# A change to a kernel

A Trainium2 kernel in raw Bass. Each change is traced through the code before it is run; then its result is given, and at the end why.

## The inputs

From the reference program:

~~~python
D_MODEL = 1024
BATCH = 1
SEQ = 512
DEPTH = 1
MEM_LEN = 256
D_MIX = D_MODEL
HEAD_DIM = 64
SG_WIDTH = D_MIX // 2
SG_GROUPS = SG_WIDTH // HEAD_DIM
SG_CHUNK = 128
NSA_WIDTH = D_MIX - SG_WIDTH
NSA_HEADS = NSA_WIDTH // HEAD_DIM
NSA_KV_HEADS = 2
NSA_GROUP = NSA_HEADS // NSA_KV_HEADS
KV_WIDTH = NSA_KV_HEADS * HEAD_DIM
N_BRANCH = 3
CMP_BLOCK = 32
CMP_STRIDE = 16
CMP_HIDDEN = 256
SLC_BLOCK = 64
SLC_TOPK = 16
WINDOW = 512
Q_BLOCK = 128
FORCE_SCORE = 1e4
IN_COLS = 2 * SG_WIDTH + NSA_WIDTH + 6 * KV_WIDTH + NSA_HEADS * N_BRANCH
MEM_HEADS = 4
MEM_HEAD_DIM = 128
D_FF = 4 * D_MODEL
EPS = 1e-6
DEPTH_2 = 2
CTX_LEN = 256
GRID_W = 64
BLOCK = 128
WINDOW_2 = 128
ROPE_BASE = 10000.0
NEG_INF = -1e30
H_A = 8
HKV_A = 2
G_A = H_A // HKV_A
HD_A = 64
SCALE_A = HD_A ** -0.5
H_B = 8
Q_LORA = 384
KV_LORA = 256
NOPE_B = 64
ROPE_B = 32
V_B = 64
SCALE_B = (NOPE_B + ROPE_B) ** -0.5
W_C = 512
CONV_K = 3
W_BRANCH = 512
D_IN = sum(IN_SIZES)
_drawn_inputs = setup_inputs
def setup_inputs(seed=0):
    out = dict(first_inputs(seed))
    for name, value in second_inputs(seed + 1).items():
        if name != "x":
            out[name + "_2"] = value
    return out
def setup_inputs(seed=0):
    import zlib
    import numpy as np
    out = dict(_drawn_inputs(seed))
    spreads = {}
    factors = {'sg_ln_g': 3.626,
     'sg_ln_b': 8.0,
     'q_norm_g': 4.827,
     'k_norm_g': 4.498,
     'cmp_b1': 4.65,
     'cmp_b2': 2.822,
     'norm_mem_g': 8.0,
     'mem_kv_norm_g': 8.0,
     'mem_q_norm_g': 8.0,
     'mem_k_norm_g': 8.0,
     'ctx_2': 3.513,
     'b_mod_2': 5.667,
     'g_post_2': 4.857,
     'sink_2': 8.0,
     'g_qa_2': 8.0,
     'w_qb_2': 3.324,
     'g_kva_2': 8.0}
    for name, (base, spread) in spreads.items():
        noise = np.random.default_rng([zlib.crc32(name.encode()), seed]).standard_normal(out[name].shape)
        drawn = base * np.exp(spread * noise) if base else spread * noise
        out[name] = jnp.asarray(drawn.astype(out[name].dtype))
    for name, factor in factors.items():
        out[name] = (out[name] * factor).astype(out[name].dtype)
    return out
~~~

## The kernel

This version passes the check below. Parts that the changes do not touch are left out, as marked.

~~~python
from contextlib import ExitStack
from dataclasses import dataclass
from typing import Any, Callable
import numpy as np
import concourse.bass as bass
from concourse import mybir
F32 = mybir.dt.float32
F32R = mybir.dt.float32r
BF16 = mybir.dt.bfloat16
ACT = mybir.ActivationFunctionType
ALU = mybir.AluOpType
AX = mybir.AxisListType
# ... lines 13 to 17 left out
NW = 3
NH = 2
# ... lines 20 to 23 left out
SHARED = {
    "once_v": ("set", "vec", "cb", "sk", "kcraw", "pos", "wt", "kraw", "vv", "kk", "gtp", "gt", "gq", "qraw", "fbc", "fb",
               "cmpb", "kcn", "vcm", "vsum", "vmean", "vc", "lnrec", "vls", "vln", "sgs", "am", "ccz", "cca", "cc", "gq2",
# ... lines 27 to 42 left out
    def done(self, name, *key):
        assert (name, *key) not in self.table, (name, key)
        home = HOME.get(name, name)
        self.count[home] = self.count.get(home, 0) + 1
        self.table[(name, *key)] = self.count[home]
        return self.sem(home), 1
# ... lines 49 to 52 left out
    def at(self, name, *key):
        return self.sem(HOME.get(name, name)), self.known[(name, *key)] if self.known else 1
class Ring:
    def __init__(self, n, known):
        self.order, self.free, self.where, self.known = list(range(n)), [()] * (n + 1), {}, known
    def take(self, key, *freed):
# ... lines 59 to 62 left out
        before, self.free[i] = self.free[i], freed
        return i, before
# ... lines 65 to 70 left out
class Block:
# ... lines 72 to 82 left out
    u0: int = 0
    units: int = 0
    def of(self, W):
# ... lines 86 to 89 left out
class Unit:
    n: int
    b: Block
    kind: str
# ... lines 94 to 96 left out
    before: Any
def unit_plan(blocks):
    units, homes, made, phases = [], [], {}, []
    owner, order, half, at, open_ = [(0, None)] * 8, 0, 0, 0, False
    for b in blocks:
        if b.ring:
# ... lines 103 to 105 left out
            b.u0 = len(units)
            if b.ring == "sums":
                forms = (("R", 0, 128), ("T2", 0, 0), ("T1", 0, 0), ("T3", 0, 0), ("R", 4, 128), ("R", 4, 0), ("T4", 0, 0))
            else:
                forms = [("R", k, c) for c in (0, 128) for k in range(0, b.kt, 4)]
            for kind, k, c in forms:
                u = Unit(len(units), b, kind, k, c, at % 8, owner[at % 8][1])
# ... lines 113 to 117 left out
            for j in range(2):
                made[b.name, 2 * b.part + j] = (("made", b.name, 2 * b.part + j) if b.ring == "sums" else
                                                ("prod", b.u0 + (j + 1) * len(forms) // 2 - 1))
            phases[-1][1] = len(units)
        elif b.split:
# ... lines 123 to 131 left out
    rows, at = {}, [0, 0, 0]
# ... lines 133 to 191 left out
def weight_blocks(I, C):
# ... lines 193 to 197 left out
    def cut(name, src, part=None, kt=8, ring=""):
# ... lines 199 to 215 left out
    W = I["w_in"][0]
# ... lines 217 to 248 left out
    at = 12
# ... lines 250 to 262 left out
    for l in range(2):
        W = I["w_in_2"][l]
# ... lines 265 to 287 left out
        cut(f"cc{l}", W[:, 2976:3488], ring="sums")
        cut(f"uc{l}", W[:, 3488:4000], ring="sums")
        cut(f"bc{l}", W[:, 2464:2976], ring="sums")
# ... lines 291 to 307 left out
def build(nc, I, C, out, known):
    ctx = ExitStack()
    with ctx:
        marks = Marks(nc, ctx, known and known["marks"])
        done, landed, at = marks.done, marks.landed, marks.at
# ... lines 313 to 317 left out
        ring_units, homes, made, phases = unit_plan(blocks)
        of = {}
        for b in blocks:
            of.setdefault(b.name, []).append(b)
        lead, s = {}, 1
        for i, b in enumerate(blocks):
            lead[i] = []
            while s < len(split) and split[s].n <= i + NW - (not b.split) and not any(x.split or x.ring for x in blocks[i + 1:split[s].n]):
                lead[i].append(s)
                s += 1
        def sb(name, *shape, dt=F32, scope=ctx):
            return scope.enter_context(nc.sbuf_tensor(name, list(shape), dt))
# ... lines 330 to 332 left out
        WB = [sb(f"WB{i}", 128, 8, 256) for i in range(NW)]
        WH = [sb(f"WH{i}", 128, 8, 256, dt=F32R) for i in range(NH)]
        with ExitStack() as sk:
            WT = [sb(f"WT{i}", 128, 8, 256, scope=sk) for i in range(NH)]
# ... lines 337 to 354 left out
        XD = nc.dram_tensor("xd", (128, 8 * NT), F32, kind="Internal").ap().rearrange("p (f t) -> p f t", t=NT)
# ... lines 356 to 444 left out
        def place(W, u):
            return W[u.slot // 4][:, 2 * (u.slot % 4):2 * (u.slot % 4) + 2, :].rearrange("p a (b c) -> p (a b) c", c=128)
        def quarter(b, k, c):
            return WB[b.n % NW][:, k:k + 4, c:c + 128]
        def banks(name, p, h):
            one, two = P(name, 2 * p + 1), P(name, 2 * p)
            return one[:, 0:h], one[:, 512:512 + h], two[:, 0:h], two[:, 512:512 + h]
        def in_sums(name):
            return of[name][0].ring == "sums"
# ... lines 454 to 467 left out
        def steps_of(name, part, tick):
            b = of[name][part]
            for i in range(b.units):
                tick(b.u0 + i)
# ... lines 472 to 628 left out
        def tensor_program(pe):
            def slot(key, *freed):
                i, before = ps.take(key if isinstance(key, tuple) else (key,), *freed)
                for m in before:
# ... lines 633 to 637 left out
            def unit_of(n):
                pe.wait_ge(*at("wul", n))
                return place(WH, ring_units[n]), place(WL, ring_units[n])
            def plain(name, part, x, n, freed, ready=None):
                b = of[name][part]
                for c in range(2):
                    j = 2 * part + c
                    D = slot((name, j), *freed(j))
                    for i in range(b.kt // 4):
                        u = b.u0 + c * (b.kt // 4) + i
# ... lines 648 to 660 left out
            def sums(name, part, h, freed, ready=None):
                b = of[name][part]
# ... lines 663 to 669 left out
                def product(i, D, x, add=False, needs=None):
                    wh, wl = unit_of(b.u0 + i)
# ... lines 672 to 678 left out
                    t.then_inc(*done("prod", b.u0 + i))
# ... lines 680 to 689 left out
            def loaded(b):
                pe.wait_ge(*at(f"w{b.n % NW}", b.n))
                return WB[b.n % NW]
            def linear(name, x, width, freed, ready=None, parts=None, pace=0, after=None, cut=0):
                for b in of[name] if parts is None else [of[name][p] for p in parts]:
# ... lines 695 to 720 left out
            def linear_pair(name, x, n, freed, ready):
                b = of[name][0]
# ... lines 723 to 922 left out
            def mod_step(i):
# ... lines 924 to 926 left out
                b = of["mod"][i]
                D = slot(("mod", i), ("modr", i))
                W = loaded(b)
                if i == 0:
                    pe.wait_ge(*at("cc"))
# ... lines 932 to 950 left out
            R = loaded(of["misc"][0])
# ... lines 952 to 962 left out
            R = loaded(of["sgw"][0])
            for h in range(2):
                D = slot(("sgw", h), ("wt", h))
# ... lines 966 to 979 left out
            for b in of["v"]:
                drain(linear_tok(b, hx(NX), lambda k: [], 4, ("vt", b.part)))
            def hidden(kv):
                D = slot(("cmph", kv), ("hpre", kv))
                pe.wait_ge(*at("fb", kv))
                for u in range(2):
                    W = loaded(of[f"cw{kv}"][u])
# ... lines 987 to 990 left out
            def second(kv):
# ... lines 992 to 1001 left out
                W = loaded(of[f"cx{kv}"][0])
# ... lines 1003 to 1026 left out
            pe.wait_ge(*at("wt", 1))
# ... lines 1028 to 1048 left out
            def aside():
                yield from paced_norm("am", 4, 512)
                R = loaded(of["mem"][0]).rearrange("p (a b) c -> p a (b c)", a=2)
# ... lines 1052 to 1057 left out
                for b in of["mv"]:
# ... lines 1059 to 1077 left out
            def ctx_in():
                R = loaded(of["ctx"][0]).rearrange("p (a b) c -> p a (b c)", a=2)
# ... lines 1080 to 1088 left out
            def mod_next():
# ... lines 1090 to 1092 left out
                elif i is not None:
# ... lines 1094 to 1104 left out
            for l in range(2):
# ... lines 1106 to 1125 left out
                for half in range(2):
                    ps.order = [0, 1, 2, 3]
                    b = of[f"wqb{l}"][half]
                    wh, wl = (b.of(w) for w in whole(b))
# ... lines 1130 to 1143 left out
                    b = of[f"wkvb{l}"][half]
                    wh, wl = (b.of(w) for w in whole(b))
# ... lines 1146 to 1198 left out
                    if i % 2 and i > 1:
                        turn_tile(i // 2 - 1)
                attend(att[f"a{l}"], values())
                merge(0)
                for name in ("cc", "uc", "bc"):
                    x_blocks(f"{name}{l}", (0, 1), lambda j: [(f"{name}_", l, j)])
                merge(2)
                linear_pair(f"o{l}", hx(nt), nt, lambda j: [("ot_a", l, j)], lambda k: [("ml_d" if k % 2 else "ml_p", l, k)])
                drain(linear(f"o{l}", hx(nt), nt, lambda j: [("ot_a", l, j)], parts=[1, 2, 3]))
                N = f"o{l}"
                if l == 1:
                    sum_columns_late(N, 8, nt, ("on", l, 7))
                    spread_columns(N, nt)
                else:
                    D = slot(("norm", N), ("on", l, 7))
                    pe.wait_ge(*at("nadd", N, 6))
                    add_columns(D, 0, nt, RB[rb[N]], True, False)
                    E = slot(("norm", "h1"), ("hn", "h1x", 7), ("hn", "h1c", 7))
                    pe.wait_ge(*at("nadd", "oo", 6))
                    add_columns(E, 0, nt, AC[1], True, False)
                    pe.wait_ge(*at("cross", 6, "sum"))
                    add_columns(E, 6, nt, AC[0], False, False)
                    pe.wait_ge(*at("sq", N, 7))
                    add_columns(D, 0, nt, SA[sa[N, 7]], False, True).then_inc(*done("nsum", N))
                    pe.wait_ge(*at("cross", 7))
                    add_columns(E, 6, nt, SD[sd["cross", 7]], False, True)
                    pe.wait_ge(*at("sq", "oo", 7))
                    add_columns(E, 0, nt, SA[sa["oo", 7]], False, True).then_inc(*done("nsum", "h1"))
                    spread_columns(N, nt)
                    spread_columns("h1", nt)
            for h in range(2):
                for i in range(4):
                    D = slot(("out", h, i), ("out_a" if i % 2 or h == 0 else "out_d", h, i))
                    for f in range(4):
                        if i == 0:
                            pe.wait_ge(*at("xt_d" if f == 3 else "xt_p", 1, 4 * h + f))
                        t = pe.transpose(D[:, f * 128:(f + 1) * 128], XTc[:, 4 * h + f, i * 128:(i + 1) * 128], cm("ident"))
                    t.then_inc(*done("tr", "out", h, i))
        def scalar_program(act):
            def taken(ring, bufs, key, *freed):
                i, before = ring.take(key, *freed)
                for m in before:
                    act.wait_ge(*at(*m))
                return bufs[i]
            def split_hi(s):
                b = split[s]
                if homes[s][1]:
                    act.wait_ge(*at(*homes[s][1]))
                act.wait_ge(*at(f"w{b.n % NW}", b.n))
                act.activation(b.of(WH[homes[s][0]]), b.of(WB[b.n % NW]), ACT.Copy).then_inc(*done("wh", s))
            def unit_hi(n):
# ... lines 1250 to 1262 stand in the diff
            run, hi_at = [0], [0]
            def his(n):
                while hi_at[0] < min(n, phases[run[0]][1]):
                    unit_hi(hi_at[0])
                    hi_at[0] += 1
            def tick(n):
                his(n + 6)
            joined = []
            def sums_of(name, part, h):
                n = of[name][part].u0
                tick(n)
                if joined:
                    act.wait_ge(*at(*joined[-1]))
                joined.append(made[name, 2 * part + 1])
                act.wait_ge(*at("prod", n))
                act.activation(U2[:, 0:h], banks(name, part, h)[0], ACT.Copy).then_inc(*done("u1", name, part))
                yield
                for i in range(1, 7):
                    tick(n + i)
                    yield
            def sum_high(l, b, i, h):
                for g in range(2):
                    act.wait_ge(*at("sum", l, b, i, g))
                    act.activation(SH[i, g][:, :, 0:h], SF[i, g][:, :, 0:h], ACT.Copy).then_inc(*done("sumh", l, b, i, g))
            def begin(name, part=0):
                for s in lead[of[name][part].n]:
                    split_hi(s)
            def sq(N, f, src, ready, freed=None, k1=128, last=None):
                n = src.shape[-1]
                if N in ("x", "bt", "mq1") and f == 0:
                    D = RB[rb.pin(N, 2)[0]]
                elif f == 0 and freed is not None:
                    D = taken(rb, RB, N, freed)
                elif f == last:
                    D = taken(sa, SA, (N, f), freed)
                else:
                    D = taken(sa, SA, (N, f), ("nadd", N, f))
                act.wait_ge(*at(*ready))
                act.activation(D[0:k1, 0:n], src, ACT.Square).then_inc(*done("sq", N, f))
            def root(N, n, size, freed=None):
                w = n // 128
                D = RS[:, rs.pin(N, 4)[0], :] if N == "x" else taken(rs, [RS[:, i, :] for i in range(4)], N, ("nbc", N))
                act.wait_ge(*at("nsum", N))
                act.activation(D[:, 0:w], P("norm", N)[:, 0:w], ACT.Sqrt, bias=EP[:, 0:1], scale=1.0 / size).then_inc(*done("nroot", N))
            def root_wide(N, n, size):
                act.wait_ge(*at("nsum", N))
                act.activation(RB[rb[N]][:, 0:n], P("norm", N)[:, 0:n], ACT.Sqrt, bias=EP[:, 0:1], scale=1.0 / size).then_inc(*done("nroot", N))
            def hi(N, f, dst, shift=None):
                n = dst.shape[-1]
                act.wait_ge(*at("hn", N, f))
                src = SD[sd["hn", N, f]][:, 0:n]
# ... lines 1314 to 1496 left out
            D = taken(sa, SA, "cc", ("cc",))
# ... lines 1498 to 1613 left out
            for l in range(2):
# ... lines 1615 to 1813 left out
                def weights():
                    for name in ("cc", "uc", "bc"):
                        for p in range(2):
                            yield from sums_of(f"{name}{l}", p, nt // 2)
                def outputs():
                    for j in range(4):
                        for _ in range(6 if j % 2 == 0 else 1):
                            yield
                        act.wait_ge(*at(*made[f"cc{l}", j]))
                        for src, o, n, s_ in pieces(f"cc{l}", j, segs[l], nt):
                            t = act.activation(ZP[:, j, o + 1 + 2 * s_:o + 1 + 2 * s_ + n], src, ACT.Copy)
                        t.then_inc(*done("cc_", l, j))
                together(weights(), outputs())
                merge(2)
                m_high(6)
                m_high(7)
                act.wait_ge(*at("ml_p", l, 6))
                act.wait_ge(*at("ml_d", l, 7))
                act.dma_start(XTc[:, :, :], XD[:, :, :]).then_inc(*landed("unspill", l + 1))
                N = f"o{l}"
                act.activation(TL[:, :], EP[:, :], ACT.Sqrt)
                for j in range(8):
                    if j % 2 == 0:
                        begin(f"o{l}", j // 2)
                    act.wait_ge(*at("lin", N, j))
                    D = taken(rb, RB, N, ("nsum", N)) if j == 0 else taken(sa, SA, (N, j), ("nsum", N) if j == 7 else ("nadd", N, j))
                    act.activation(D[:, 0:nt], P(N, j)[:, 0:nt], ACT.Square, scale=0.5).then_inc(*done("sq", N, j))
                    for o, n, s_ in segs[l]:
                        t = act.activation(OT[:, j, o:o + n], P(N, j)[:, o:o + n], ACT.Copy, scale=GM[:, l, 1, j, s_:s_ + 1])
                    t.then_inc(*done("ot_a", l, j))
                    if l == 0:
                        D = AC[1] if j == 0 else taken(sa, SA, ("oo", j), ("nsum", "h1") if j == 7 else ("nadd", "oo", j))
                        act.wait_ge(*at("ot_a", l, j))
                        act.activation(D[:, 0:nt], OT[:, j, 0:nt], ACT.Square).then_inc(*done("sq", "oo", j))
                root(N, nt, 1024)
                if l == 0:
                    D = taken(rs, [RS[:, i, :] for i in range(4)], "h1", ("nbc", "h1"))
                    act.wait_ge(*at("uv", 3))
                    act.activation(D[:, 0:6], D[:, 0:6], ACT.Sqrt, bias=EP[:, 0:1], scale=1.0 / 1024).then_inc(*done("nroot", "h1"))
            for h in range(2):
                for i in range(4):
                    if i % 2 or h == 0:
                        act.wait_ge(*at("tr", "out", h, i))
                        act.activation(ot[:, i, h * 512:(h + 1) * 512], P("out", h, i)[:, 0:512], ACT.Copy).then_inc(*done("out_a", h, i))
        def vector_program(dve):
            def taken(key, *freed):
                i, before = sd.take(key, *freed)
                for m in before:
                    dve.wait_ge(*at(*m))
                return SD[i]
            def begin(name, part=0):
                for s in lead[of[name][part].n]:
                    split_lo(s)
            def split_lo(s):
                b = split[s]
                dve.wait_ge(*at("wh", s))
                i = homes[s][0]
                dve.tensor_tensor(b.of(WL[i]), b.of(WB[b.n % NW]), b.of(WH[i]).bitcast(F32), ALU.subtract).then_inc(*done("wl", s))
            def unit_sum(n):
                u = ring_units[n]
                b = u.b
                if u.kind == "T2":
# ... lines 1876 to 1891 stand in the diff
                dve.wait_ge(*at("wuh", n))
                dve.tensor_tensor(place(WL, u), src, place(WH, u).bitcast(F32), ALU.subtract).then_inc(*done("wul", n))
            run, sum_at, lo_at = [0], [0], [0]
            def los(n):
                while sum_at[0] < min(n + 2, phases[run[0]][1]):
                    unit_sum(sum_at[0])
                    sum_at[0] += 1
                while lo_at[0] < min(n, phases[run[0]][1]):
                    unit_lo(lo_at[0])
                    lo_at[0] += 1
            def tick(n):
                los(n + 5)
            def sums_of(name, part, h):
                a, d, c, bb = banks(name, part, h)
                n = of[name][part].u0
                v5 = quarter(of[name][part], 0, 128)[:, 0:h // 128, :]
                def wide(ap):
                    return ap.rearrange("p (k c) -> p k c", c=128)
                tick(n)
                yield
                tick(n + 1)
                dve.wait_ge(*at("prod", n + 1))
                dve.wait_ge(*at("u1", name, part))
                dve.tensor_tensor(U2[:, 0:h], U2[:, 0:h], bb, ALU.add).then_inc(*done("u2", name, part))
                yield
                tick(n + 2)
                dve.wait_ge(*at("prod", n + 2))
                dve.wait_ge(*at("u2", name, part))
                dve.tensor_tensor(v5, wide(U2[:, 0:h]), wide(c), ALU.add).then_inc(*done("v5", name, part))
                yield
                tick(n + 3)
                dve.wait_ge(*at("prod", n + 3))
                dve.wait_ge(*at("v5", name, part))
                dve.tensor_tensor(wide(bb), v5, wide(d), ALU.add).then_inc(*done("c22", name, part))
                yield
                tick(n + 4)
                yield
                tick(n + 5)
                dve.wait_ge(*at("prod", n + 5))
                dve.tensor_tensor(c, U2[:, 0:h], c, ALU.add).then_inc(*done(*made[name, 2 * part]))
                yield
                tick(n + 6)
                dve.wait_ge(*at("prod", n + 6))
                dve.tensor_tensor(d, U2[:, 0:h], d, ALU.add).then_inc(*done(*made[name, 2 * part + 1]))
                yield
            def whole_quarter(dst, k0, e, g, h, key):
                k = slice(k0 + 2 * g, k0 + 2 * g + 2)
                dve.tensor_tensor(dst, HH[:, k, e * h:(e + 1) * h].bitcast(F32), HL[:, k, e * h:(e + 1) * h].bitcast(F32), ALU.add
                                  ).then_inc(*done("quarter", *key, g))
            def sum_low(l, b, i, h):
                for g in range(2):
                    dve.wait_ge(*at("sumh", l, b, i, g))
                    dve.tensor_tensor(SL[i, g][:, :, 0:h], SF[i, g][:, :, 0:h], SH[i, g][:, :, 0:h].bitcast(F32), ALU.subtract
# ... lines 1945 to 1951 left out
            def low_half(N, f, lo, hi, shift=None):
# ... lines 1953 to 1955 left out
                if shift is None:
                    t = dve.tensor_tensor(lo, src, hi.bitcast(F32), ALU.subtract)
                else:
                    t = dve.scalar_tensor_tensor(lo, src, shift, hi.bitcast(F32), ALU.add, ALU.subtract)
# ... lines 1960 to 1972 left out
            def low_raw(N, f, lo, hi, src, gain):
                dve.wait_ge(*at("hh", N, f))
                dve.scalar_tensor_tensor(lo, src, gain, hi.bitcast(F32), ALU.mult, ALU.subtract).then_inc(*done("hl_d", N, f))
# ... lines 1976 to 1988 left out
            def attend(A, fill=()):
                fill = iter(fill)
                for s in range(A.n + 4):
# ... lines 1992 to 2034 left out
                    if A.name == "mem" and s >= 4:
                        h, n = A.units[s - 4]["put"]
                        dve.wait_ge(*at("ohh", h, n))
                        dve.tensor_tensor(ol[:, h, n * 128:(n + 1) * 128], A.O(s - 4)[:, 0:128],
                                          oh[:, h, n * 128:(n + 1) * 128].bitcast(F32), ALU.subtract).then_inc(*done("ohl", h, n))
# ... lines 2040 to 2119 left out
            for h in range(2):
                dve.wait_ge(*at("tr", "sgw", h))
                dve.tensor_tensor(wT[:, 4 * h:4 * h + 4, :], P("sgw", h)[:, 0:512].rearrange("p (a b) -> p a b", b=128),
                                  cm("upto").unsqueeze(1).to_broadcast([128, 4, 128]), ALU.mult).then_inc(*done("wt", h))
# ... lines 2124 to 2264 left out
            th = SA[sa["cc"]][:, 0:16].rearrange("p (a b) -> p a b", b=8)
            dve.scalar_tensor_tensor(th, th, 1.0, cin, ALU.add, ALU.mult).then_inc(*done("cca"))
            dve.wait_ge(*at("cca"))
            dve.tensor_scalar(CC[:, :, 0:2], SA[sa["cc"]][:, 0:16].rearrange("p (a b) -> p b a", b=8), 0.5, None, ALU.mult
                              ).then_inc(*done("cc"))
# ... lines 2270 to 2411 left out
            for l in range(2):
                for i, (name, base, one, op) in enumerate((("g_pre", 8, 1.0, ALU.add), ("g_post", 16, 0.5, ALU.mult))):
                    r = rows[name] + 8 * l
                    g = VC[:, r // 128, r % 128:r % 128 + 8].unsqueeze(2).to_broadcast([128, 8, 2])
                    t = dve.scalar_tensor_tensor(GM[:, l, i, :, :], MOD[:, l, base:base + 8, :], one, g, op, ALU.mult)
            t.then_inc(*done("modm"))
            dve.wait_ge(*at("modm"))
            for l in range(2):
# ... lines 2420 to 2437 left out
                def low_parts(f):
                    for N, o, n, s_ in sides:
                        dve.wait_ge(*at("hh", N, f))
                        dve.scalar_tensor_tensor(HL[:, f, o:o + n], SD[sd["hn", f"h{l}", f]][:, o:o + n], MOD[:, l, f, s_:s_ + 1],
                                                 HH[:, f, o:o + n].bitcast(F32), ALU.add, ALU.subtract).then_inc(*done("hl_d", N, f))
# ... lines 2443 to 2460 left out
                for j in range(3):
# ... lines 2462 to 2464 left out
                    dve.scalar_tensor_tensor(QLl[:, j, 0:nt], P(f"ql{l}", j)[:, 0:nt], LS[:, 2, j:j + 1], QLh[:, j, 0:nt].bitcast(F32),
                                             ALU.mult, ALU.subtract).then_inc(*done("qll", l, j))
# ... lines 2467 to 2480 left out
                for k in range(2):
                    dve.wait_ge(*at("kvh", l, k))
                    dve.tensor_tensor(KVLl[:, k, :], KVL[:, k, :], KVLh[:, k, :].bitcast(F32), ALU.subtract).then_inc(*done("kvlo", l, k))
# ... lines 2484 to 2504 left out
                def sum_(b, i):
                    for g in range(2):
                        key = ("sum", l, b, i, g)
                        if b == 1:
                            if i == 1:
                                dve.wait_ge(*at("quarter", l, 1, 3, 1))
                            elif i != 3:
                                dve.wait_ge(*at("sum", l, 1, i // 2, g))
                            one, two, op = {1: (whole(2, g), whole(1, g), ALU.add), 2: (sf(1, g), whole(0, g), ALU.subtract),
                                            3: (whole(0, g), whole(1, g), ALU.subtract), 4: (whole(3, g), sf(2, g), ALU.subtract)}[i]
                        else:
                            if i in (1, 4):
                                whole_quarter(sf(i, g), 4, 1 if i == 1 else 0, g, h, (l, 0, i))
                                dve.wait_ge(*at("quarter", l, 0, i, g))
                            if i != 3:
                                dve.wait_ge(*at(*(("sum", l, 0, i // 2, g) if i > 1 else ("quarter", l, 0, 3, g))))
                            else:
                                dve.wait_ge(*at("quarter", l, 0, 2, g))
                            one, two, op = {1: (sf(1, g), sf(3, g), ALU.add), 2: (sf(1, g), sf(2, g), ALU.subtract),
                                            3: (sf(2, g), sf(3, g), ALU.subtract), 4: (sf(4, g), sf(2, g), ALU.subtract)}[i]
                        dve.tensor_tensor(sf(i, g), one, two, op).then_inc(*done(*key))
# ... lines 2526 to 2534 left out
                def m_low(j):
                    dve.wait_ge(*at("mh", l, j))
                    dve.tensor_tensor(HL[:, j, 0:nt], M[:, j, 0:nt], HH[:, j, 0:nt].bitcast(F32), ALU.subtract).then_inc(*done("ml_d", l, j))
# ... lines 2538 to 2633 left out
                def q_low(j):
                    for e in range(2):
                        h = 2 * j + e
                        dve.wait_ge(*at("qh", l, h))
                        dve.tensor_tensor(QA[64 - 64 * e:128 - 64 * e, h, 0:nt], SA[sa["qa", l, j]][64 * e:64 * e + 64, 0:nt],
                                          QA[64 * e:64 * e + 64, h, 0:nt].bitcast(F32), ALU.subtract).then_inc(*done("ql", l, h))
                for kvh in range(2):
                    rows_ = slice(64 * kvh, 64 * kvh + 64)
                    dve.wait_ge(*at("kh2", l, kvh))
                    for half in range(2):
                        t = dve.tensor_tensor(KAl[64 * half:64 * half + 64, kvh, :], KR[rows_, :], KAh[rows_, kvh, :].bitcast(F32), ALU.subtract)
# ... lines 2645 to 2660 left out
                def uc_out(j):
                    dve.wait_ge(*at("cc_", l, j))
                    dve.wait_ge(*at(*made[f"uc{l}", j]))
                    for src, o, n, s_ in pieces(f"uc{l}", j, segs[l], nt):
# ... lines 2665 to 2677 left out
                def bc_out(j):
                    dve.wait_ge(*at("cy", l, j, len(segs[l]) - 1, 2))
                    dve.wait_ge(*at(*made[f"bc{l}", j]))
                    y = beside(f"bc{l}", Y[:, j, 0:nt])
                    dve.tensor_tensor(y, y, result(f"bc{l}", j, nt), ALU.mult).then_inc(*done("bc_", l, j))
                def products():
                    for name in ("cc", "uc", "bc"):
# ... lines 2685 to 2694 left out
                        yield
                        yield
                        conv(j)
                        for _ in range(3):
                            yield
                    bc_out(0)
                    yield
                    bc_out(1)
                    yield
                    yield
                    conv(2)
                together(products(), outputs())
                merge(2)
                m_low(7)
                N = f"o{l}"
                def cross(f):
                    D = AC[0] if f == 0 else taken(("cross", f), ("nsum", "h1") if f == 7 else ("cross", f, "sum"))
                    dve.wait_ge(*at("ot_a", l, f))
                    dve.tensor_tensor(D[:, 0:nt], XTc[:, f, 0:nt], OT[:, f, 0:nt], ALU.mult).then_inc(*done("cross", f))
                    if 0 < f < 7:
                        dve.wait_ge(*at("cross", f))
                        dve.tensor_tensor(AC[0][:, 0:nt], AC[0][:, 0:nt], D[:, 0:nt], ALU.add).then_inc(*done("cross", f, "sum"))
                for j in range(8):
                    if j % 2 == 0:
                        begin(f"o{l}", j // 2)
                    if l == 0:
                        if j == 3:
                            dve.wait_ge(*at("unspill", l + 1))
                        for f in {3: (0, 1), 4: (2, 3), 5: (4, 5), 6: (6,), 7: (7,)}.get(j, ()):
                            cross(f)
                inverse(N, nt // 128)
                if l == 0:
                    E, r, q = P("norm", "h1"), RS[:, rs[N], 0:6], QS[:, 0:6]
                    dve.wait_ge(*at("nrec", N))
                    dve.wait_ge(*at("nsum", "h1"))
                    dve.tensor_tensor(q, E[:, 0:6], r, ALU.mult).then_inc(*done("uv", 0))
                    dve.wait_ge(*at("uv", 0))
                    dve.scalar_tensor_tensor(q, E[:, 6:12], 2.0, q, ALU.mult, ALU.add).then_inc(*done("uv", 1))
                    dve.wait_ge(*at("uv", 1))
                    dve.tensor_tensor(q, q, r, ALU.mult).then_inc(*done("uv", 2))
                    dve.wait_ge(*at("uv", 2))
                    dve.tensor_tensor(RS[:, rs["h1"], 0:6], HS[:, 0:6], q, ALU.add).then_inc(*done("uv", 3))
                else:
                    dve.wait_ge(*at("nbc", N))
                    for f in range(8):
                        dve.tensor_tensor(OT[:, f, 0:nt], OT[:, f, 0:nt], P("norm", N)[:, 0:nt], ALU.mult).then_inc(*done("on", l, f))
                        if f % 4 == 3:
                            dve.wait_ge(*at("on", l, f))
                            dve.wait_ge(*at("unspill", l + 1))
                            dve.tensor_tensor(XTc[:, f, 0:nt], XTc[:, f, 0:nt], OT[:, f, 0:nt], ALU.add).then_inc(*done("xt_d", l, f))
            for i in (0, 2):
# ... lines 2746 to 2751 stand in the diff
                if f > 1:
                    pool.wait_ge(*at("nadd", N, f - 1))
                pool.tensor_tensor(acc, acc, SA[sa[N, f]][0:k1, 0:n], ALU.add).then_inc(*done("nadd", N, f))
            def low_half(N, f, lo, hi):
                n = lo.shape[-1]
                pool.wait_ge(*at("hh", N, f))
                pool.tensor_tensor(lo, SD[sd["hn", N, f]][:, 0:n], hi.bitcast(F32), ALU.subtract).then_inc(*done("hl_p", N, f))
            def norm(N, nf, n, h0=0):
                for f in range(1, nf):
                    add_sq(N, f, n)
                for f in range(0, nf, 2):
                    low_half(N, f, HL[:, h0 + f, 0:n], HH[:, h0 + f, 0:n])
            def attend(A, fill=()):
                fill = iter(fill)
                for s in range(A.n + 4):
                    u = s - 1
                    if 0 <= u < A.n and u % 2:
                        un = A.units[u]
                        lo, hi = un["lies"]
                        r, Pb = list(A.stat(u))[3], A.pb(u)[:, lo:hi]
                        pool.wait_ge(*at("rr", A.name, u))
                        if un["gate"] is not None:
                            t = pool.tensor_scalar(Pb, Pb, r, un["gate"], ALU.mult, ALU.mult)
                        else:
                            t = pool.tensor_scalar(Pb, Pb, r, None, ALU.mult)
                        if un["rowmask"]:
                            t.then_inc(*done("scp", A.name, u))
                            pool.wait_ge(*at("scp", A.name, u))
                            t = pool.tensor_scalar(Pb, Pb, cm("rowmask"), None, ALU.mult)
                        t.then_inc(*done("sc_p", A.name, u))
                    next(fill, None)
                drain(fill)
            def attend_pairs(A, fill):
                fill = iter(fill)
                for s in range(A.steps + 3):
                    next(fill, None)
                    if 0 <= s - 1 < A.steps:
                        u = 2 * s - 1
                        un = A.units[u]
                        lo, hi = un["span"]
                        Pb = A.pb(u)[:, lo:hi]
                        pool.wait_ge(*at("rr", A.name, s - 1))
                        t = pool.tensor_scalar(Pb, Pb, A.stat(u, 3), un["gate"], ALU.mult, ALU.mult)
                        if un["rowmask"]:
                            t.then_inc(*done("scp", A.name, u))
                            pool.wait_ge(*at("scp", A.name, u))
                            t = pool.tensor_scalar(Pb, Pb, cm("rowmask"), None, ALU.mult)
                        t.then_inc(*done("sc_p", A.name, u))
                    if 0 <= s - 3 < A.steps:
                        un = A.units[2 * s - 6]
                        j, n = un["put"]
# ... lines 2803 to 2809 left out
            def low_raw(N, f, lo, hi, src, gain, ready, before=None):
                pool.wait_ge(*at(*ready))
                if before is not None:
                    pool.wait_ge(*at("hl_p", *before))
# ... lines 2814 to 2817 left out
                pool.tensor_tensor(lo, SG[:, :], hi.bitcast(F32), ALU.subtract).then_inc(*done("hl_p", N, f))
# ... lines 2819 to 2842 left out
            attend_pairs(att["nsa"], aside())
            for f in range(1, 6):
                add_sq("n2", f, NX)
            for f in LOW_BY_POOL["n2"]:
                low_raw("n2", f, HL[:, f, 0:NX], HH[:, f, 0:NX], XTb[:, f, 0:NX], vec("norm_mem", f), ("xo", f),
                        ("n2", 4) if f == 7 else ("bt", 2))
            for f in (6, 7):
                add_sq("n2", f, NX)
            attend(att["mem"])
            for f in range(8):
                if f in LOW_BY_POOL["n3"]:
                    low_raw("n3", f, HL[:, f, 0:NX], HH[:, f, 0:NX], XTb[:, f, 0:NX], vec("norm_ffn", f), ("xm", f),
                            ("n3", f - 2) if f else ("n2", 7))
                if f:
                    add_sq("n3", f, NX)
            for g in range(4):
                for j in range(8):
                    pool.wait_ge(*at("fh", g, j))
                    pool.tensor_tensor(FL[:, j, :], SD[sd["f", g, j]][:, 0:512], FH[:, j, :].bitcast(F32), ALU.subtract).then_inc(*done("fl", g, j))
                    if g == 1 and j:
                        add_sq("h0c", j, NC)
            for f in range(1, 7):
                add_sq("h0x", f, NX)
            def residual(l, f, nt):
                pool.wait_ge(*at("on", l, f))
                pool.tensor_tensor(XTc[:, f, 0:nt], XTc[:, f, 0:nt], OT[:, f, 0:nt], ALU.add).then_inc(*done("xt_p", l, f))
            for l in range(2):
                nt = nts[l]
                for f in (0, 1):
                    if l == 1:
                        residual(0, f, NT)
                for f in range(8):
                    if l == 1 and f < 6:
                        residual(0, f + 2, NT)
                    if f in LOW_IN_POOL:
                        pool.wait_ge(*at("hh", f"h{l}", f))
                        pool.tensor_tensor(HL[:, f, :], SD[sd["hn", f"h{l}", f]][:, :], HH[:, f, :].bitcast(F32), ALU.subtract
                                           ).then_inc(*done("hl_p", f"h{l}", f))
                for f in (1, 2):
                    add_sq(f"qn{l}", f, nt)
                add_sq(f"kvn{l}", 1, NT)
                pool.wait_ge(*at("kr", l))
                for half in range(2):
                    if half:
                        pool.wait_ge(*at("qk", f"b{l}0", att[f"b{l}0"].n - 1))
                        pool.wait_ge(*at("sc_p", f"b{l}0", att[f"b{l}0"].n - 1))
                    for i in range(4):
                        pool.tensor_copy(KB[64:96, i, :], KL[64:96, :]).then_inc(*done("kbr", l, half, i))
                    pool.wait_ge(*at("kbr", l, half, 3))
                    attend(att[f"b{l}{half}"])
                def m_low(j):
# ... lines 2894 to 2905 stand in the diff
                            pool.wait_ge(*at("mm", b, l, j))
                            pool.tensor_tensor(M[:, j, 0:nt], M[:, j, 0:nt], SA[sa["g", b, l, j]][:, 0:nt], ALU.add).then_inc(*done("macc", b, l, j))
# ... lines 2908 to 2913 stand in the diff
                    add_sq(f"o{l}", f, nt)
                    if l == 0:
                        add_sq("oo", f, nt, acc=AC[1])
                pool.wait_ge(*at("unspill", l + 1))
            for f in (0, 1, 2, 4, 5, 6):
                residual(1, f, NX)
        def sync_program(sp):
            def load(b):
                for dst, src in b.loads(WB[b.n % NW]):
                    sp.dma_start(dst, src).then_inc(*landed(f"w{b.n % NW}", b.n))
            sp.dma_start(CM[:, :], C["cmain"]).then_inc(*landed("cm"))
            sp.dma_start(gmix[:, :], I["norm_mix_g"].rearrange("a (r c) -> (a r) c", c=128)).then_inc(*landed("gmix"))
            load(blocks[0])
            rest = [(stage_b[:, :], C["cbf"])]
            def vrow(name, src, n, c0=0, c1=128):
                r = rows[name]
                rest.append((stage[r % 128:r % 128 + n, r // 128, c0:c1], src))
            for name, key, n in (("norm_mix", "norm_mix_g", 8), ("norm_mem", "norm_mem_g", 8),
                                 ("mem_kv", "mem_kv_norm_g", 8), ("norm_ffn", "norm_ffn_g", 8),
                                 ("mem_q", "mem_q_norm_g", 1), ("mem_k", "mem_k_norm_g", 1),
                                 ("c", "c_2", 8), ("g_pre", "g_pre_2", 16), ("g_post", "g_post_2", 16),
                                 ("g_qa", "g_qa_2", 6), ("g_kva", "g_kva_2", 4), ("b_mod", "b_mod_2", 48)):
                vrow(name, I[key].rearrange("a (r c) -> (a r) c", c=128), n)
            vrow("mix_out", I["mix_out_g"].rearrange("a b (r c) -> (a b r) c", c=128), 8)
            vrow("cmp_b1", I["cmp_b1"].rearrange("a b (r c) -> (a b r) c", c=128), 4)
            for h in (0, 64):
                vrow("q_norm", I["q_norm_g"], 1, h, h + 64)
                vrow("k_norm", I["k_norm_g"].rearrange("a b c -> (a b) c"), 3, h, h + 64)
                vrow("cmp_b2", I["cmp_b2"].rearrange("a b c -> (a b) c"), 2, h, h + 64)
            vrow("c_ctx", I["c_ctx_2"].rearrange("(r c) -> r c", c=128), 8)
            vrow("conv", I["conv_w_2"].rearrange("a b (r c) -> (a b r) c", c=128), 24)
            rest.append((srow[:, :], I["sink_2"].rearrange("(o a) b -> o (a b)", o=1)))
            for i, (dst, src) in enumerate(rest):
                if i == 1:
                    sp.wait_ge(*at("set", "stage"))
                sp.dma_start(dst, src).then_inc(*landed("consts", *([] if i == len(rest) - 1 else [i])))
            for b in blocks[1:]:
                if b.n >= NW:
                    before = blocks[b.n - NW]
                    if before.ring == "sums":
                        sp.wait_ge(*at("c22", before.name, before.part))
                        sp.wait_ge(*at("wul", before.u0 + 5))
                    elif before.ring:
                        sp.wait_ge(*at("wul", before.u0 + before.units - 1))
                    elif before.split:
                        sp.wait_ge(*at("wl", before.s))
                    else:
                        sp.wait_ge(*at(*before.freed))
                load(b)
            for h in range(2):
                for i in range(4):
# ... lines 2965 to 2990 left out
def declare(nc, inputs):
    arrays, I, C = {}, {}, {}
    for name in _INS:
        a = np.ascontiguousarray(inputs[name])
        arrays[f"in_{name}_dram"] = a
        I[name] = nc.dram_tensor(f"in_{name}_dram", a.shape, mybir.dt.from_np(a.dtype), kind="ExternalInput").ap()
    for name, a in CONSTS.items():
        arrays[f"in_{name}_dram"] = a
        C[name] = nc.dram_tensor(f"in_{name}_dram", a.shape, mybir.dt.from_np(a.dtype), kind="ExternalInput").ap()
    out = nc.dram_tensor("out_0_dram", (1, NX, 1024), F32, kind="ExternalOutput").ap()
# ... lines 3001 to 3011 left out
~~~

## The check

Each version is built for the chip and then run in the instruction-level simulator with its race detector on. The run must end, and the outputs must be finite and agree with the reference within bounds. A version can fail by a data race, a semaphore race, a deadlock, NaN or inf, wrong values, a read of memory that it has not written, or a refusal by the build. The simulator fills memory that was never written with NaN and refuses most reads of bytes that still belong to an earlier tile. The race detector takes semaphore waits and drains, with what follows from them, as order. Queue order serves between TensorE's matmuls and transposes, except in the row-tile case below; on another engine it does not order a compute instruction's write after an earlier compute instruction's read, whatever the distance. It also counts as data races, when nothing orders them, two engines on one PSUM bank and 32-partition quadrant, reads included; two matmuls from different row tiles of one tiling mode into one bank and quadrant; and two Pool instructions in which different Q7 cores both read or both write the same 16 partitions, the cores being counted from each operand's start partition. A wait on an engine's compute instruction covers its earlier compute instructions. Most reads of SBUF or PSUM bytes last written under another tensor's name are refused, padding included.

## Change 1, to the kernel above

~~~diff
--- before.py
+++ after.py
@@ -1250,13 +1250,13 @@
                 u = ring_units[n]
                 b = u.b
                 if u.kind in ("T1", "T3", "T4"):
-                    act.wait_ge(*at("wt", n))
+                    act.wait_ge(*at("ts1" if u.kind == "T1" else "ts", n))
                     act.activation(place(WH, u), place(WT, u), ACT.Copy).then_inc(*done("wuh", n))
                 else:
                     if u.before:
                         act.wait_ge(*at(*u.before))
                     if u.kind == "T2":
-                        act.wait_ge(*at("wt", n))
+                        act.wait_ge(*at("ts2", n))
                     else:
                         act.wait_ge(*at(f"w{b.n % NW}", b.n))
                     act.activation(place(WH, u), quarter(b, u.k, u.c), ACT.Copy).then_inc(*done("wuh", n))
@@ -1876,16 +1876,9 @@
                     one = ring_units[n + 1]
                     dve.wait_ge(*at(f"w{b.n % NW}", b.n))
                     dve.wait_ge(*at(*one.before))
-                    dve.tensor_tensor(place(WT, one), quarter(b, 0, 0), quarter(b, 0, 128), ALU.subtract).then_inc(*done("wt", n + 1))
-                    dve.wait_ge(*at("wt", n + 1))
-                    dve.tensor_tensor(quarter(b, 0, 0), quarter(b, 4, 0), place(WT, one), ALU.subtract).then_inc(*done("wt", n))
-                elif u.kind == "T3":
-                    dve.wait_ge(*at(*u.before))
-                    dve.wait_ge(*at("wt", n - 2))
-                    dve.tensor_tensor(place(WT, u), quarter(b, 0, 0), quarter(b, 0, 128), ALU.subtract).then_inc(*done("wt", n))
-                elif u.kind == "T4":
-                    dve.wait_ge(*at(*u.before))
-                    dve.tensor_tensor(place(WT, u), quarter(b, 4, 128), quarter(b, 0, 0), ALU.subtract).then_inc(*done("wt", n))
+                    dve.tensor_tensor(place(WT, one), quarter(b, 0, 0), quarter(b, 0, 128), ALU.subtract).then_inc(*done("ts1", n + 1))
+                    dve.wait_ge(*at("ts1", n + 1))
+                    dve.tensor_tensor(quarter(b, 0, 0), quarter(b, 4, 0), place(WT, one), ALU.subtract).then_inc(*done("ts2", n))
             def unit_lo(n):
                 u = ring_units[n]
                 src = place(WT, u) if u.kind in ("T1", "T3", "T4") else quarter(u.b, u.k, u.c)
@@ -2746,6 +2739,15 @@
                 dve.wait_ge(*at("tr", "out", 1, i))
                 dve.tensor_copy(ot[:, i, 512:1024], P("out", 1, i)[:, 0:512]).then_inc(*done("out_d", 1, i))
         def gpsimd_program(pool):
+            def weights_sums(name, part):
+                b = of[name][part]
+                for n in (b.u0 + 3, b.u0 + 6):
+                    u = ring_units[n]
+                    pool.wait_ge(*at(f"w{b.n % NW}", b.n))
+                    pool.wait_ge(*at("ts2", b.u0 + 1))
+                    pool.wait_ge(*at(*u.before))
+                    pool.tensor_tensor(place(WT, u), *((quarter(b, 0, 0), quarter(b, 0, 128)) if u.kind == "T3" else
+                                                       (quarter(b, 4, 128), quarter(b, 0, 0))), ALU.subtract).then_inc(*done("ts", n))
             def add_sq(N, f, n, k1=128, acc=None):
                 acc = (RB[rb[N]] if acc is None else acc)[0:k1, 0:n]
                 pool.wait_ge(*at("sq", N, f))
@@ -2894,12 +2896,19 @@
                     pool.wait_ge(*at("mh", l, j))
                     pool.tensor_tensor(HL[:, j, 0:nt], M[:, j, 0:nt], HH[:, j, 0:nt].bitcast(F32), ALU.subtract).then_inc(*done("ml_p", l, j))
                 def merge(b):
+                    if b == 2:
+                        weights_sums(f"z2{l}", 1)
+                    weights_sums(f"g{b}{l}", 0)
                     for j in range(4):
                         pool.wait_ge(*at("yh", b, l, j))
                         pool.tensor_tensor(YL[:, j, 0:nt], SA[sa["z", b, l, j]][:, 0:nt], YH[:, j, 0:nt].bitcast(F32), ALU.subtract
                                            ).then_inc(*done("yl", b, l, j))
-                    if b != 1:
-                        for j in range(8):
+                    for j in range(8):
+                        if j % 2 == 0 and j < 6:
+                            weights_sums(f"g{b}{l}", j // 2 + 1)
+                        if b == 0 and j == 6:
+                            weights_sums(f"cc{l}", 0)
+                        if b != 1:
                             if b == 2 and j == 6:
                                 for k in (0, 2, 4):
                                     m_low(k)
@@ -2908,6 +2917,11 @@
                 merge(1)
                 attend(att[f"a{l}"])
                 merge(0)
+                weights_sums(f"cc{l}", 1)
+                for name in (f"uc{l}", f"bc{l}"):
+                    for p in range(2):
+                        weights_sums(name, p)
+                weights_sums(f"z2{l}", 0)
                 merge(2)
                 m_low(6)
                 for f in range(1, 7):
~~~

### Trace

1. The hunks, in order.
 - ACT `unit_hi`: T1 copies now wait on `ts1`, T3 and T4 copies on `ts`, and the T2 copy on `ts2`. All three waited on `wt` before.
 - DVE `unit_sum`: the T1 and T2 results mark `ts1` and `ts2`. The T3 and T4 branches go, and with them `u.before` (twice) and `wt, n - 2`.
 - Pool gains `weights_sums`: waits on `w{b.n % NW}`, `ts2` and `u.before`, then T3 and T4 subtractions from WB into WT, marking `ts`.
 - Pool `merge(b)`: calls for z2 part 1, g parts 0 to 3 and cc part 0, placed among the `yl` and `macc` work.
 - Pool between `merge(0)` and `merge(2)`: calls for cc 1, uc 0 and 1, bc 0 and 1, and z2 0.

2. Unit numbers. With u0 = n, the forms are n R(0,128), n+1 T2, n+2 T1, n+3 T3, n+4 R(4,128), n+5 R(4,0), n+6 T4. The new loop `(b.u0 + 3, b.u0 + 6)` therefore picks T3 and T4, and `ts2` at `b.u0 + 1` is the T2 unit. The operand pairs match the removed branches: quarter(0,0) − quarter(0,128), and quarter(4,128) − quarter(0,0).

3. Does Pool read settled inputs? quarter(0,0) is overwritten by the T2 subtraction on DVE, which marks `ts2`; Pool waits on that mark. quarter(0,128) and quarter(4,128) come from the load, covered by `pool.wait_ge(*at(f"w{b.n % NW}", b.n))`. Both units need the new quarter(0,0), and both have the wait in their own trip.

4. Does ACT read settled copies? `place(WT, u)` for T3 and T4 is guarded by `ts` with key n, T1 by `ts1` and T2's quarter(0,0) by `ts2`. The writers carry exactly those names: `done("ts1", n + 1)` from the T2 trip has T1's number, and `done("ts2", n)` has T2's.

5. Is the WT slot free when Pool writes it? Pool keeps `pool.wait_ge(*at(*u.before))`. The lines that update `owner`, from which `u.before` is taken, are left out, but it is the mark the removed DVE branches waited on for the same slot. If the previous owner was read by DVE in its `unit_lo`, on Pool that read must be covered by a wait. The `ts2` wait covers earlier DVE instructions. DVE's sums run only two units ahead of its lows: before T2 of unit n+1, `los(n+5)` or earlier calls have run the lows of several preceding units. A slot comes round after eight units, as `at % 8` suggests. For T4 at n+6 the old owner would be n−2. Its consumer PE waits `wul`, so a `prod` mark covers the read and a `wul` mark is itself that read. ACT's earlier read precedes, because `unit_lo` waits on `wuh`.

6. Removed DVE waits: does anything on DVE depend on them? `unit_lo` writes the WL slot of T3 or T4 after `dve.wait_ge(*at("wuh", n))`. ACT reached `wuh` after `ts`, and Pool reached `ts` after `u.before`. The chain replaces the lost waits. ACT's own WH write for these kinds has the same chain through `ts`.

7. Suspicion: `v5` on DVE overwrites quarter(0,128), which Pool now reads for T3. `prod n + 2` is only T1's product. `sums_of` runs `tick(n)` first, so `los(n + 5)` runs `unit_lo` for n to n+4, including T3 at n+3. That low waits on `wuh` n+3, hence on `ts` n+3. Before `v5`, `tick(n + 2)` gives `los(n + 7)`, so the low of T4 at n+6 is also past its `wuh`. The bound `phases[run[0]][1]` is at least the end of the block, since `phases[-1][1] = len(units)` follows every ring block. The write is ordered after both Pool reads.

8. Suspicion: SP reloads WB while Pool's T4 still reads it. SP waits on `c22` and on `wul` of u0+5, neither being T4's own mark. `c22` comes after `tick(n + 3)`, which has passed `unit_lo(n + 6)` and so `wuh` n+6 and `ts` n+6. The reload is closed by `c22` through that chain.

9. Deadlock: can Pool be stuck in `weights_sums` while others need its later work? Lookahead first. At the last step of a block, `tick(n + 6)` on DVE makes lows to n+10, which is T3 of the next block where that one is a sums block too and follows directly; ACT makes highs to n+11. So there one block's T3 must be issued before the previous block's results finish.
 - j = 0 in `merge`: part 1 is issued before `mm` 0. Its T4 waits, on an eight-unit turn, for an earlier product, whose Pool inputs are already issued.
 - j = 2 and j = 4: parts 2 and 3 come after `macc` 1 and 3. `mm` 1 is due after a `tick` that needs T3 of part 1, already issued.
 - j = 6, b = 0: cc 0 precedes `macc` 6 and 7, which the lookahead after g part 3 needs. Its T4 would wait for a product that comes before `mm` 6, so `macc` 6 cannot be a requirement of it.
 - After that cc 1, uc, bc and z2 0 follow with no other Pool work. `merge(2)` starts with z2 1 and g2 0 before `yl`. If the ring turn is eight, g2 0's T4 waits for unit 5 of z2 1, before z results 2 and 3 exist. Only the two results of part 0 then hold unfreed z tiles in SA.
 - b = 1 skips `macc`, so no `macc` delays its parts.
 The plan lines of z and g, and the size of SA, are left out; the printed calls follow cc, uc, bc, z2, g2.

10. Semaphores. `ts` is incremented by Pool alone and `ts1`, `ts2` by DVE alone, each in order, so no wait can be met by another increment. `wt` keeps its `sgw` uses on DVE and PE's `at("wt", 1)`. Three more homes may be added; the Trainium skill gives 256 semaphores per core, of which some are reserved, and the total cannot be formed because most of SHARED is left out.

11. Legality and Pool neighbours. All operands are F32 in SBUF; the Trainium skill bars GpSimd from PSUM. It also warns that consecutive Pool instructions do not hold the Q7 cores together, but T3 and T4 start at partition 0 over 128 partitions, so each core keeps its own 16, and T4 does not read T3's result. Neighbouring `yl` and `macc` touch other buffers.

12. Weighing. No printed path is left unordered. The riskiest access is Pool's T3 read of quarter(0,128) against `v5`, closed by `dve.wait_ge(*at("wuh", n))` in `unit_lo`, reached through `tick` before `v5`. What remains is the unseen semaphore total and block order, with deadlock the likeliest failure after that. A pass is expected.

Verdict before the run: it passes the check (chance of passing: 77 in 100).

### Result

The version passed the check. It also gave the right result on a Trainium2 chip.

## Why change 1 passed

A near version deadlocked:

~~~text
DeadlockException: Deadlock detected!
simulate(): machine quiescent with 53 timeline(s) still parked — deadlock:
  core 0 I-11405: parked on SemWait { wait: SyncWait { sync_type: semaphore, id: 104, ant_name: Some("s_once_v"), wait_mode: sem_ge_imm, wait_value: Some(83), wait_reg: None }, receive_overhead_ns: 29 }
  core 0 I-1142
~~~

From that version to this one:

~~~diff
--- before.py
+++ after.py
@@ -1251,5 +1251,5 @@
                 b = u.b
                 if u.kind in ("T1", "T3", "T4"):
-                    act.wait_ge(*at("wt1" if u.kind == "T1" else "wt", n))
+                    act.wait_ge(*at("ts1" if u.kind == "T1" else "ts", n))
                     act.activation(place(WH, u), place(WT, u), ACT.Copy).then_inc(*done("wuh", n))
                 else:
@@ -1257,5 +1257,5 @@
                         act.wait_ge(*at(*u.before))
                     if u.kind == "T2":
-                        act.wait_ge(*at("wt2", n))
+                        act.wait_ge(*at("ts2", n))
                     else:
                         act.wait_ge(*at(f"w{b.n % NW}", b.n))
@@ -1877,7 +1877,7 @@
                     dve.wait_ge(*at(f"w{b.n % NW}", b.n))
                     dve.wait_ge(*at(*one.before))
-                    dve.tensor_tensor(place(WT, one), quarter(b, 0, 0), quarter(b, 0, 128), ALU.subtract).then_inc(*done("wt1", n + 1))
-                    dve.wait_ge(*at("wt1", n + 1))
-                    dve.tensor_tensor(quarter(b, 0, 0), quarter(b, 4, 0), place(WT, one), ALU.subtract).then_inc(*done("wt2", n))
+                    dve.tensor_tensor(place(WT, one), quarter(b, 0, 0), quarter(b, 0, 128), ALU.subtract).then_inc(*done("ts1", n + 1))
+                    dve.wait_ge(*at("ts1", n + 1))
+                    dve.tensor_tensor(quarter(b, 0, 0), quarter(b, 4, 0), place(WT, one), ALU.subtract).then_inc(*done("ts2", n))
             def unit_lo(n):
                 u = ring_units[n]
@@ -2745,8 +2745,8 @@
                     u = ring_units[n]
                     pool.wait_ge(*at(f"w{b.n % NW}", b.n))
-                    pool.wait_ge(*at("wt2", b.u0 + 1))
+                    pool.wait_ge(*at("ts2", b.u0 + 1))
                     pool.wait_ge(*at(*u.before))
                     pool.tensor_tensor(place(WT, u), *((quarter(b, 0, 0), quarter(b, 0, 128)) if u.kind == "T3" else
-                                                       (quarter(b, 4, 128), quarter(b, 0, 0))), ALU.subtract).then_inc(*done("wt", n))
+                                                       (quarter(b, 4, 128), quarter(b, 0, 0))), ALU.subtract).then_inc(*done("ts", n))
             def add_sq(N, f, n, k1=128, acc=None):
                 acc = (RB[rb[N]] if acc is None else acc)[0:k1, 0:n]
~~~

The easiest place to break was the mark name, not the data. `done` numbers a mark per home: `home = HOME.get(name, name)`, then `self.count[home]`, as the programs are written. The printed `SHARED` entry puts `wt` in `once_v` with `vec`, `kraw`, `cca`, `cc` and others. The printed marks among those, `done("wt", h)`, `done("cca")` and `done("cc")`, are DVE's. In the kernel before the change every printed `wt` mark was also DVE's, so one engine's order made the counts meaningful.

The near version let Pool mark T3 and T4 with `done("wt", n)`. Pool's increments then joined the numbering that DVE uses, although no printed wait keeps the two engines in that order. The message shows an instruction parked on `s_once_v` at 83. Likely it needs an increment whose issuer is itself waiting; the message names no engine or pair.

`done("ts", n)` and ACT's wait on `ts` take Pool's marks out of `once_v`, unless the left-out lines of `SHARED` put `ts` there, and the pass speaks against that. The deciding rule comes from the code: a count in a home is reliable only if no increment that it counts has an issuer that is itself waiting for that count, and no later-numbered increment can happen in place of one that it counts. The homes of `ts`, `wt1` and `wt2` are left out.

The moved reads hold too: `unit_lo` waits on `wuh` before `v5` and `c22`, which orders Pool's reads before the overwrite and the reload.

The trace in hindsight. Steps 7 and 8 decided the data side: `tick(n)` runs lows to n+4, `tick(n + 2)` to n+6, so both Pool reads precede `v5` and `c22`. Step 9's deadlock doubt and step 10's total are settled for this version. Step 10 reached "`ts` is incremented by Pool alone" from the name and did not examine the `SHARED` mapping, where the near version broke; the home of `ts` is left out. Steps 5 and 9 also rested on unseen lines: how `at` advances and what fills `owner`, and so `u.before`. The chip run gave the right result for this version; the near version has no chip run.

To carry over. When a marked instruction moves to another engine, look up which shared semaphore its mark name belongs to and check that all increments counted there still happen in the numbered order.
